# A change to a kernel

A Trainium2 kernel in Tile for eight cores. Each change is traced through the code before it is run; then its result is given, and at the end why.

## The inputs

From the reference program:

~~~python
D_MODEL = 1024
BATCH = 1
SEQ = 2048
DEPTH = 1
CTX_LEN = 256
GRID_W = 64
D_FOURIER = 512
N_FOURIER_GROUPS = 4
FOURIER_GROUP = D_FOURIER // N_FOURIER_GROUPS
D_RET = 512
N_RET_HEADS = 4
RET_HEAD_DIM = D_RET // N_RET_HEADS
D_MIX = D_FOURIER + D_RET
IN_SPLITS = (D_FOURIER, 2 * D_FOURIER, 2 * D_FOURIER + D_RET,
             2 * D_FOURIER + 2 * D_RET, 2 * D_FOURIER + 3 * D_RET)
D_IN = 2 * D_FOURIER + 4 * D_RET
RET_CHUNK = 128
ROPE_BASE = 10000.0
QK_SCALE = RET_HEAD_DIM ** -0.5
EPS = 1e-6
kernel_name = "hymba_fnet_retnet_prefix_dit_block"
_drawn_inputs = setup_float32
def setup_float32(seed: int = 0) -> dict:
    key = jax.random.key(0)
    ks = jax.random.split(key, 16)
    n = jax.random.normal
    base_gamma = 1.0 - 2.0 ** (-5.0 - np.arange(N_RET_HEADS, dtype=np.float32))
    base_logit = jnp.asarray(np.log(base_gamma / (1.0 - base_gamma)), jnp.float32)
    return {
        "x": n(ks[0], (BATCH, SEQ, D_MODEL), jnp.float32),
        "c": n(ks[1], (BATCH, D_MODEL), jnp.float32),
        "ctx": n(ks[2], (BATCH, CTX_LEN, D_MODEL), jnp.float32),
        "c_ctx": n(ks[3], (D_MODEL,), jnp.float32),
        "w_ada": n(ks[4], (DEPTH, D_MODEL, 3 * D_MODEL), jnp.float32) * (0.5 * D_MODEL ** -0.5),
        "b_ada": n(ks[5], (DEPTH, 3 * D_MODEL), jnp.float32) * 0.01,
        "g_pre": 1.0 + 0.02 * n(ks[6], (DEPTH, D_MODEL), jnp.float32),
        "g_post": 1.0 + 0.02 * n(ks[7], (DEPTH, D_MODEL), jnp.float32),
        "w_in": n(ks[8], (DEPTH, D_MODEL, D_IN), jnp.float32) * D_MODEL ** -0.5,
        "w_fourier": n(ks[9], (DEPTH, N_FOURIER_GROUPS, FOURIER_GROUP, FOURIER_GROUP), jnp.float32) * FOURIER_GROUP ** -0.5,
        "decay_logit": base_logit[None, None, :] + 0.05 * n(ks[10], (DEPTH, 2, N_RET_HEADS), jnp.float32),
        "ret_gn_gain": 1.0 + 0.02 * n(ks[11], (DEPTH, D_RET), jnp.float32),
        "w_out": n(ks[12], (DEPTH, D_MIX, D_MODEL), jnp.float32) * D_MIX ** -0.5,
    }
def setup_float32(seed=0):
    import zlib
    import numpy as np
    out = dict(_drawn_inputs(seed))
    spreads = {}
    factors = {'b_ada': 4.183, 'g_pre': 5.489, 'g_post': 8.0, 'ret_gn_gain': 8.0}
    for name, (base, spread) in spreads.items():
        noise = np.random.default_rng([zlib.crc32(name.encode()), seed]).standard_normal(out[name].shape)
        drawn = base * np.exp(spread * noise) if base else spread * noise
        out[name] = __import__('jax').numpy.asarray(drawn.astype(out[name].dtype))
    for name, factor in factors.items():
        out[name] = (out[name] * factor).astype(out[name].dtype)
    return out
def setup_inputs():
    return {k: jnp.asarray(v).astype(jnp.bfloat16) for k, v in setup_float32(0).items()}
~~~

## The kernel

This version passes the check below.

~~~python
import math
import numpy as np
import ml_dtypes
from concourse import mybir, bass
from concourse.libnrt import PhysicalAddress, get_dma_mask_from_physical, logical_to_physical_core_id
BF = mybir.dt.bfloat16
F32 = mybir.dt.float32
ACT = mybir.ActivationFunctionType
ALU = mybir.AluOpType
ENG = mybir.EngineType
GROUP = [list(range(8))]
EPS = 1e-6
DEPTH = 3
def input_shard_spec():
    ax = ("core_a", "core_b", "hbm")
    return {"w_ada": (None, None, ax), "b_ada": (None, ax), "x": (None, ax, None)}
def _consts():
    bf = ml_dtypes.bfloat16
    p = np.arange(128)
    dft = np.zeros((8, 128, 8, 2, 2, 128), np.float32)
    for r in range(8):
        for par in range(2):
            n = 128 * np.arange(8)[:, None, None] + p[None, :, None]
            ang = 2 * np.pi * ((n * (256 * r + 2 * p + par)[None, None, :]) % 2048) / 2048
            dft[r, :, :, par, 0, :] = np.cos(ang).transpose(1, 0, 2)
            dft[r, :, :, par, 1, :] = np.sin(ang).transpose(1, 0, 2)
    inv = 10000.0 ** (-np.arange(32, dtype=np.float32) / 32)
    rot = np.zeros((8, 128, 2, 2, 128), np.float32)
    for r in range(8):
        for t in range(2):
            pos = 256 * r + 128 * t + p
            ar = (pos // 64)[:, None] * inv[None, :]
            ac = (pos % 64)[:, None] * inv[None, :]
            rot[r, :, t, 0, :] = np.concatenate([np.cos(ar), np.cos(ar), np.cos(ac), np.cos(ac)], 1)
            rot[r, :, t, 1, :] = np.concatenate([-np.sin(ar), np.sin(ar), -np.sin(ac), np.sin(ac)], 1)
    a128 = 2 * np.pi * ((p[:, None] * p[None, :]) % 128) / 128
    cm = np.concatenate([np.eye(128), np.cos(a128) / 512, -np.sin(a128) / 512], 1)
    d = p[None, :] - p[:, None]
    cols = np.stack([127 - p, p, 255 - p, p, 127 - p, 128 + p], 1)
    cd = np.concatenate([np.maximum(d, 0), np.maximum(-d, 0),
                         np.broadcast_to(p + 1, (128, 128)), np.broadcast_to(128 - p, (128, 128)), cols], 1)
    return dft.reshape(8, 128, 4096).astype(bf), rot.reshape(8, 128, 512).astype(bf), np.concatenate([cm, cd], 1).astype(bf)
def kernel(tc, ins, outs):
    nc = tc.nc
    x, ctx = ins["x"][0], ins["ctx"][0]
    w_ada, b_ada = ins["w_ada"][0], ins["b_ada"][0]
    w_in, w_out = ins["w_in"][0], ins["w_out"][0]
    out = outs[0][0]
    dft_np, rot_np, cm_np = _consts()
    dft_d = nc.inline_tensor(dft_np, name="dft_tab")
    rot_d = nc.inline_tensor(rot_np, name="rot_tab")
    cm_d = nc.inline_tensor(cm_np, name="cm_tab")
    pid = nc.partition_id()
    hd = pid // 2
    with tc.sbuf_pool(name="sb", bufs=1) as sb, tc.sbuf_pool(name="wk", bufs=2) as wk, \
            tc.psum_pool(name="ps", bufs=1) as ps, \
            tc.manual_schedule(engines={ENG.PE, ENG.Activation, ENG.DVE, ENG.Pool, ENG.SP}):
        def pa(name, shape=(128, 512), dt=F32):
            return ps.tile(list(shape), dt, name=name, tag="a", bufs=4)
        def pt(name, shape, dt=BF):
            return ps.tile(list(shape), dt, name=name, tag="t", bufs=2)
        cs = sb.tile([128, 8, 2], BF, name="cs")
        cst = sb.tile([128, 2, 8], BF, name="cst")
        wa = sb.tile([128, 8, 384], BF, name="wa", tag="s1")
        cm = sb.tile([128, 384 + 518], BF, name="cm")
        vrow = sb.tile([32, 128], BF, name="vrow")
        dl = sb.tile([128, 2, 4], BF, name="dl")
        xt = sb.tile([128, 2, 1024], BF, name="xt")
        ct = sb.tile([128, 2, 1024], BF, name="ct", tag="ct")
        wpair = [sb.tile([128, 2, 8, 512], BF, name="w%d" % i, tag="w%d" % i) for i in range(3)]
        W_V, W_K, W_F, W_Q, W_FG, W_RG = (wpair[0][:, 0], wpair[0][:, 1], wpair[1][:, 0], wpair[1][:, 1],
                                          wpair[2][:, 0], wpair[2][:, 1])
        wo = sb.tile([128, 8, 1024], BF, name="wo")
        wc = sb.tile([128, 8, 192], BF, name="wc")
        dft = sb.tile([128, 8, 2, 256], BF, name="dft")
        rot = sb.tile([128, 2, 2, 128], BF, name="rot")
        wf = sb.tile([128, 4, 128], BF, name="wf")
        eps = sb.tile([128, 1], F32, name="eps")
        lnsc = sb.tile([128, 1], F32, name="lnsc")
        warm = sb.tile([128, 1], F32, name="warm")
        nc.vector.memset(vrow[:], 0.0)
        nc.vector.memset(eps[:], EPS)
        mhalf = sb.tile([128, 2], F32, name="mhalf")
        nc.vector.memset(mhalf[:], -0.5)
        nc.vector.memset(lnsc[:], -0.5 * math.log(128.0))
        nc.scalar.dma_start(out=cst[:, 0, :], in_=ins["c"][0].rearrange("(p j) -> p j", p=128))
        nc.scalar.dma_start(out=cst[:, 1, :], in_=ins["c_ctx"].rearrange("(p j) -> p j", p=128))
        nc.scalar.activation(warm[:], eps[:], ACT.Exp)
        inflight = []
        def load(o, i):
            dma = nc.sync.dma_start(out=o, in_=i)
            if len(inflight) >= DEPTH + 3:
                tc.add_manual_dep(dma.ins, inflight[-DEPTH].ins.name,
                                  mybir.DependencyInfo(mybir.DependencyClass.Sync, mybir.DependencyReason.DATA))
            inflight.append(dma)
        wav = w_ada.rearrange("(p j) n -> p j n", p=128)
        load(wa[:, 0:4], wav[:, 0:4])
        load(wa[:, 4:8], wav[:, 4:8])
        load(cm[:], cm_d[:, :])
        nc.gpsimd.dma_start(out=vrow[20:23, :], in_=b_ada.rearrange("(a f) -> a f", f=128))
        nc.gpsimd.dma_start(out=vrow[0:8, :], in_=ins["g_pre"][0].rearrange("(a f) -> a f", f=128))
        nc.gpsimd.dma_start(out=vrow[8:16, :], in_=ins["g_post"][0].rearrange("(a f) -> a f", f=128))
        nc.gpsimd.dma_start(out=vrow[16:20, :], in_=ins["ret_gn_gain"][0].rearrange("(a f) -> a f", f=128))
        nc.gpsimd.dma_start(out=dl[:].rearrange("p a b -> p (a b)"),
                            in_=ins["decay_logit"][0].rearrange("a b -> (a b)").partition_broadcast(128))
        load(xt[:], x.rearrange("(t p) d -> p t d", p=128))
        win = w_in.rearrange("(k p) n -> p k n", p=128)
        def load_w(o, col):
            for h in range(2):
                load(o[:, 4 * h:4 * h + 4], win[:, 4 * h:4 * h + 4, col:col + 512])
        load_w(W_V, 2048)
        load(rot[:].rearrange("p a b c -> p (a b c)"), rot_d[bass.ds(pid, 1)][0])
        load_w(W_K, 1536)
        load_w(W_F, 0)
        load(ct[:], ctx.rearrange("(t p) d -> p t d", p=128))
        load(wc[:, :, 0:128], win[:, :, bass.ds(hd * 128 + 1536, 128)])
        load(wc[:, :, 128:192], win[:, :, bass.ds(pid * 64 + 2048, 64)])
        load_w(W_Q, 1024)
        load_w(W_FG, 512)
        load_w(W_RG, 2560)
        load(wf[:], ins["w_fourier"][0].rearrange("g c d -> c g d"))
        for h in range(2):
            load(dft[:, 4 * h:4 * h + 4].rearrange("p a b c -> p (a b c)"), dft_d[bass.ds(pid, 1), :, 2048 * h:2048 * h + 2048][0])
        wov = w_out.rearrange("(k p) n -> p k n", p=128)
        for h in range(4):
            load(wo[:, 2 * h:2 * h + 2], wov[:, 2 * h:2 * h + 2])
        ident = cm[:, 0:128]
        D0 = 384
        csf = sb.tile([128, 2, 8], F32, name="csf")
        nc.scalar.activation(csf[:], cst[:], ACT.Exp, scale=-1.0)
        nc.vector.tensor_scalar(csf[:], csf[:], 1.0, None, ALU.add)
        nc.vector.reciprocal(csf[:], csf[:])
        nc.vector.tensor_tensor(cs[:].rearrange("p j c -> p c j"), csf[:], cst[:], ALU.mult)
        ada_ps = pa("ada_ps", (128, 3, 2))
        for j in range(8):
            for b in range(3):
                nc.tensor.matmul(ada_ps[:, b, :], wa[:, j, 128 * b:128 * b + 128], cs[:, j, :], start=j == 0 and b == 0, stop=j == 7,
                                 skip_group_check=True)
        vps = pt("vps", (128, 32))
        nc.tensor.transpose(vps[:], vrow[:], ident[0:32, 0:32])
        vc = sb.tile([128, 32], F32, name="vc")
        nc.vector.tensor_copy(vc[:], vps[:])
        ada = sb.tile([128, 3, 2], F32, name="ada")
        nc.vector.tensor_tensor(ada[:], ada_ps[:], vc[:, 20:23].unsqueeze(2).to_broadcast([128, 3, 2]), ALU.add)
        def row_stats(src, name):
            ss = sb.tile([128, 2], F32, name=name + "ss")
            xn = sb.tile([128, 2, 1024], BF, name=name + "xn", tag="xn")
            j0 = wk.tile([128, 1024], BF, name="j0", tag="junk", bufs=1)
            j1 = wk.tile([128, 1024], BF, name="j1", tag="junk2", bufs=1)
            nc.scalar.activation(j0[:], src[:, 0, :], ACT.Square, scale=1.0 / 32, accum_out=ss[:, 0:1])
            nc.vector.scalar_tensor_tensor(j1[:], src[:, 1, :], 1.0 / 1024, src[:, 1, :], ALU.mult, ALU.mult, accum_out=ss[:, 1:2])
            nc.gpsimd.tensor_scalar(ss[:], ss[:], EPS, None, ALU.add)
            nc.gpsimd.tensor_tensor(ss[:], ss[:], mhalf[:], ALU.pow)
            for t in range(2):
                nc.vector.tensor_scalar(xn[:, t, :], src[:, t, :], ss[:, t:t + 1], None, ALU.mult)
            return xn
        def flip(xn):
            tps = []
            for q in range(2):
                tp = pt("tp", (128, 4, 256))
                for i in range(4):
                    for t in range(2):
                        k = 4 * q + i
                        nc.tensor.transpose(tp[:, i, 128 * t:128 * t + 128], xn[:, t, 128 * k:128 * k + 128], ident)
                tps.append(tp)
            return tps
        def modulate(tps, which, name):
            hT = sb.tile([128, 8, 256], BF, name=name, tag=name)
            for k in range(8):
                tp = tps[k // 4][:, k % 4, :]
                if k % 2 == 0:
                    nc.vector.tensor_scalar(hT[:, k, :], tp, smul[:, k, which:which + 1], sadd[:, k, which:which + 1],
                                            ALU.mult, ALU.add)
                else:
                    nc.scalar.activation(hT[:, k, :], tp, ACT.Identity, bias=sadd[:, k, which:which + 1],
                                         scale=smul[:, k, which:which + 1])
            return hT
        xn = row_stats(xt, "x")
        adall = sb.tile([128, 8, 6], F32, name="adall")
        with tc.collective(replica_groups=GROUP, shared_outs=[adall[:]], sems=1) as cc:
            inc = cc.remote_dma_broadcast_einops(adall[:], ada[:].rearrange("p a b -> p (a b)"), remote_sem=cc.sems[0],
                                                 repeat="R p f -> S p R f")
            cc.wait_inc(cc.sems[0], inc, acquire=[adall[:]])
        tps = flip(xn)
        lg = sb.tile([128, 2, 4], F32, name="lg")
        lt = sb.tile([128, 2, 4], F32, name="lt")
        nc.vector.tensor_scalar(lg[:], dl[:], 0.0, None, ALU.min)
        nc.vector.tensor_scalar(lt[:], dl[:], 0.0, None, ALU.max)
        nc.vector.tensor_tensor(lt[:], lg[:], lt[:], ALU.subtract)
        nc.scalar.activation(lt[:], lt[:], ACT.Exp)
        nc.scalar.activation(lt[:], lt[:], ACT.Ln, bias=1.0)
        nc.vector.tensor_tensor(lg[:], lg[:], lt[:], ALU.subtract)
        kd = sb.tile([128, 2, 4], F32, name="kd")
        nc.vector.tensor_tensor(kd[:], lg[:], cm[:, D0 + 512:D0 + 514].unsqueeze(2).to_broadcast([128, 2, 4]), ALU.mult)
        nc.scalar.activation(kd[:], kd[:], ACT.Exp)
        av = adall[:].rearrange("p r (b c) -> p (r b) c", c=2)
        smul = sb.tile([128, 8, 2], F32, name="smul")
        sadd = sb.tile([128, 8, 2], F32, name="sadd")
        nc.vector.scalar_tensor_tensor(smul[:], av[:, 8:16, :], 1.0, vc[:, 0:8].unsqueeze(2).to_broadcast([128, 8, 2]),
                                       ALU.add, ALU.mult)
        nc.vector.tensor_copy(sadd[:], av[:, 0:8, :])
        gcol = sb.tile([128, 8], BF, name="gcol")
        hT = modulate(tps, 0, "hT")
        nc.vector.tensor_tensor(gcol[:], av[:, 16:24, 0], vc[:, 8:16], ALU.mult)
        own = sb.tile([128, 2], F32, name="own")
        nc.gpsimd.tensor_copy(own[:].unsqueeze(2), lg[:, :, bass.ds(hd, 1)])
        marg = sb.tile([128, 3, 4, 128], F32, name="marg", tag="s2")
        mtmp = sb.tile([128, 4, 128], F32, name="mtmp")
        def bh(col):
            return cm[:, D0 + col:D0 + col + 128].unsqueeze(1).to_broadcast([128, 4, 128])
        def lb(d):
            return lg[:, d, :].unsqueeze(2).to_broadcast([128, 4, 128])
        nc.gpsimd.tensor_tensor(marg[:, 0], bh(0), lb(0), ALU.mult)
        nc.gpsimd.tensor_tensor(mtmp[:], bh(128), lb(1), ALU.mult)
        nc.gpsimd.tensor_tensor(marg[:, 0], marg[:, 0], mtmp[:], ALU.add)
        nc.gpsimd.tensor_tensor(marg[:, 1], bh(256), lb(0), ALU.mult)
        nc.gpsimd.tensor_tensor(marg[:, 2], bh(384), lb(1), ALU.mult)
        def project(w, t, name):
            pp = pa(name)
            for k in range(8):
                nc.tensor.matmul(pp[:], hT[:, k, 128 * t:128 * t + 128], w[:, k, :], start=k == 0, stop=k == 7)
            return pp
        vb = sb.tile([128, 2, 512], BF, name="vb")
        vs = sb.tile([128, 2, 4, 2, 2, 64], BF, name="vs")
        for t in range(2):
            vp = project(W_V, t, "vp")
            nc.scalar.copy(vb[:, t, :], vp[:])
            for d in range(2):
                nc.vector.tensor_tensor(vs[:, t, :, :, d, :], vb[:, t, :].rearrange("p (h e c) -> p h e c", h=4, e=2),
                                        kd[:, d, :].unsqueeze(2).unsqueeze(3).to_broadcast([128, 4, 2, 64]), ALU.mult)
        def rotary(w, t, r):
            qp = project(w, t, "qp")
            qb = wk.tile([128, 512], BF, name="qb", tag="qb")
            nc.scalar.copy(qb[:], qp[:])
            t1 = wk.tile([128, 512], BF, name="t1", tag="t1")
            t2 = wk.tile([128, 512], BF, name="t2", tag="t2")
            nc.vector.tensor_tensor(t1[:].rearrange("p (h d) -> p h d", h=4), qb[:].rearrange("p (h d) -> p h d", h=4),
                                    rot[:, t, 0, :].unsqueeze(1).to_broadcast([128, 4, 128]), ALU.mult)
            tv = t2[:].rearrange("p (h a s i) -> p h a s i", h=4, a=2, s=2)
            qv = qb[:].rearrange("p (h a s i) -> p h a s i", h=4, a=2, s=2)
            sv = rot[:, t, 1, :].rearrange("p (a s i) -> p a s i", a=2, s=2)
            for s in range(2):
                nc.vector.tensor_tensor(tv[:, :, :, s, :], qv[:, :, :, 1 - s, :],
                                        sv[:, :, s, :].unsqueeze(1).to_broadcast([128, 4, 2, 32]), ALU.mult)
            nc.vector.tensor_tensor(r[:, t, :], t1[:], t2[:], ALU.add)
        kr = sb.tile([128, 2, 512], BF, name="kr")
        for t in range(2):
            rotary(W_K, t, kr)
        f = sb.tile([128, 2, 512], BF, name="f")
        sb1 = sb.tile([128, 8, 2, 128], BF, name="sb1", tag="sbx")
        fp = project(W_F, 0, "fp")
        nc.scalar.copy(f[:, 0, :], fp[:])
        for t in range(2):
            for hp in range(2):
                sp = pa("sp", (128, 2, 256))
                for i in range(2):
                    h = 2 * hp + i
                    nc.tensor.matmul(sp[:, i, :], kr[:, t, 128 * h:128 * h + 128],
                                     vs[:, t, h].rearrange("p a b c -> p (a b c)"), start=True, stop=True)
                dst = sb1[:, 4 * hp:4 * hp + 4, t, :]
                srcv = sp[:].rearrange("p i (e c) -> p (i e) c", e=2)
                if hp == 0:
                    nc.scalar.copy(dst, srcv)
                else:
                    nc.vector.tensor_copy(dst, srcv)
        cn = row_stats(ct, "c")
        rb1 = sb.tile([128, 8, 2, 128], BF, name="rb1", tag="rbx")
        with tc.collective(replica_groups=GROUP, shared_outs=[rb1[:]], sems=1) as cc:
            inc = cc.remote_dma_broadcast_einops(rb1[:].rearrange("p r a b -> p r (a b)"), sb1[:].rearrange("p r a b -> p r (a b)"),
                                                 remote_sem=cc.sems[0], rearrange="R p S f -> S p R f")
            cc.wait_inc(cc.sems[0], inc, acquire=[rb1[:]])
        fp = project(W_F, 1, "fp")
        nc.scalar.copy(f[:, 1, :], fp[:])
        fe = sb.tile([128, 8, 2, 512], BF, name="fe")
        with tc.collective(replica_groups=GROUP, shared_outs=[fe[:]], sems=1) as cc:
            inc = cc.remote_dma_broadcast_einops(fe[:].rearrange("p r a b -> p r (a b)"), f[:].rearrange("p a b -> p (a b)"),
                                                 remote_sem=cc.sems[0], repeat="R p f -> S p R f")
            cc.wait_inc(cc.sems[0], inc, acquire=[fe[:]])
        kdc = sb.tile([128, 2, 2], F32, name="kdc")
        nc.vector.tensor_tensor(kdc[:], cm[:, D0 + 514:D0 + 518].rearrange("p (a b) -> p a b", a=2),
                                own[:].unsqueeze(1).to_broadcast([128, 2, 2]), ALU.mult)
        nc.scalar.activation(kdc[:], kdc[:], ACT.Exp)
        gam = sb.tile([128, 2], F32, name="gam")
        nc.scalar.activation(gam[:], own[:], ACT.Exp, scale=128.0)
        a1 = sb.tile([128, 2, 64, 16], F32, name="a1")
        c1 = sb.tile([128, 2, 64, 16], F32, name="c1", tag="s2")
        for d in range(2):
            nc.gpsimd.tensor_copy(a1[:, d].rearrange("p e c -> p (e c)"), gam[:, d:d + 1].to_broadcast([128, 1024]))
        nc.gpsimd.memset(a1[:, 0, :, 0], 0.0)
        nc.gpsimd.memset(a1[:, 1, :, 15], 0.0)
        ctps = flip(cn)
        hcT = modulate(ctps, 1, "hcT")
        kvc = sb.tile([128, 2, 256], BF, name="kvc")
        for t in range(2):
            cp = pa("cp", (128, 192))
            for k in range(8):
                nc.tensor.matmul(cp[:], hcT[:, k, 128 * t:128 * t + 128], wc[:, k, :], start=k == 0, stop=k == 7)
            nc.scalar.copy(kvc[:, t, 0:128], cp[:, 0:128])
            nc.vector.tensor_tensor(kvc[:, t, 128:256].rearrange("p (d e) -> p d e", d=2),
                                    cp[:, 128:192].unsqueeze(1).to_broadcast([128, 2, 64]),
                                    kdc[:, t, :].unsqueeze(2).to_broadcast([128, 2, 64]), ALU.mult)
        dec = sb.tile([128, 3, 4, 128], BF, name="dec")
        nc.scalar.activation(dec[:], marg[:], ACT.Exp, bias=lnsc[:])
        qr = sb.tile([128, 2, 512], BF, name="qr")
        rotary(W_Q, 0, qr)
        stp = pa("stp", (128, 2, 64))
        for t in range(2):
            nc.tensor.matmul(stp[:].rearrange("p d e -> p (d e)"), kvc[:, t, 0:128], kvc[:, t, 128:256], start=t == 0, stop=t == 1)
        sb2 = sb.tile([128, 16, 2, 64], BF, name="sb2", tag="sbx")
        so = sb.tile([128, 2, 64, 16], BF, name="so", tag="s1")
        r1 = rb1[:].rearrange("p r t (d e) -> p d e (r t)", d=2)
        nc.vector.tensor_copy(c1[:, 0, :, 0], stp[:, 0, :])
        nc.vector.tensor_copy(c1[:, 1, :, 15], stp[:, 1, :])
        nc.scalar.copy(c1[:, 0, :, 1:16], r1[:, 0, :, 0:15])
        nc.gpsimd.tensor_copy(c1[:, 1, :, 0:15], r1[:, 1, :, 1:16])
        fl = [[q[:, d].rearrange("p e c -> p (e c)") for q in (so, a1, c1)] for d in range(2)]
        nc.vector.tensor_tensor_scan(*fl[0], 0.0, ALU.mult, ALU.add)
        nc.vector.tensor_tensor_scan(*[q[:, ::-1] for q in fl[1]], 0.0, ALU.mult, ALU.add)
        nc.scalar.copy(sb2[:, :, 0, :].rearrange("p c e -> p e c"), so[:, 0])
        nc.gpsimd.tensor_copy(sb2[:, :, 1, :].rearrange("p c e -> p e c"), so[:, 1])
        rb2 = sb.tile([128, 8, 2, 128], BF, name="rb2", tag="rbx")
        with tc.collective(replica_groups=GROUP, shared_outs=[rb2[:]], sems=1) as cc:
            inc = cc.remote_dma_broadcast_einops(rb2[:].rearrange("p r a b -> p r (a b)"),
                                                 sb2[:].rearrange("p (r t) d e -> p r (t d e)", t=2),
                                                 remote_sem=cc.sems[0], rearrange="R p S f -> S p R f")
            cc.wait_inc(cc.sems[0], inc, acquire=[rb2[:]])
        rotary(W_Q, 1, qr)
        gtab = sb.tile([128, 1024], BF, name="gtab")
        for i in range(2):
            gt = pa("gt")
            for j in range(4):
                k = 4 * i + j
                nc.tensor.matmul(gt[:, 128 * j:128 * j + 128], gcol[:, k:k + 1].to_broadcast([128, 128]), ident, start=True, stop=True)
            nc.scalar.copy(gtab[:, 512 * i:512 * i + 512], gt[:])
        qT = sb.tile([128, 2, 3, 4, 128], BF, name="qT")
        kT = sb.tile([128, 2, 4, 128], BF, name="kT")
        for t in range(2):
            kp = pt("kp", (128, 4, 128))
            for h in range(4):
                nc.tensor.transpose(kp[:, h, :], kr[:, t, 128 * h:128 * h + 128], ident)
            nc.scalar.copy(kT[:, t], kp[:])
        sg = sb.tile([128, 8, 256], BF, name="sg")
        def gate(half, w):
            for m in range(2):
                gp = pa("gp", (128, 2, 256))
                for i in range(2):
                    c = 128 * (2 * m + i)
                    for k in range(8):
                        nc.tensor.matmul(gp[:, i, :], w[:, k, c:c + 128], hT[:, k, :], start=k == 0, stop=k == 7)
                b = 4 * half + 2 * m
                nc.scalar.activation(sg[:, b:b + 2, :], gp[:], ACT.Silu)
                if half == 1:
                    for i in range(2):
                        nc.vector.tensor_scalar(sg[:, b + i, :], sg[:, b + i, :], vc[:, 16 + 2 * m + i:17 + 2 * m + i], None, ALU.mult)
        gate(0, W_FG)
        for t in range(2):
            kp = pt("kp", (128, 4, 128))
            for h in range(4):
                nc.tensor.transpose(kp[:, h, :], qr[:, t, 128 * h:128 * h + 128], ident)
            nc.scalar.copy(qT[:, t, 0], kp[:])
            for d in range(2):
                nc.vector.tensor_tensor(qT[:, t, 1 + d], qT[:, t, 0], dec[:, 1 + d], ALU.mult)
        gate(1, W_RG)
        sT = sb.tile([128, 2, 4, 128], BF, name="sT")
        for t in range(2):
            scp = pa("scp", (128, 4, 128))
            for h in range(4):
                nc.tensor.matmul(scp[:, h, :], kT[:, t, h, :], qT[:, t, 0, h, :], start=True, stop=True)
            nc.vector.tensor_tensor(sT[:, t], scp[:], dec[:, 0], ALU.mult)
        fs = sb.tile([128, 2, 8, 512], BF, name="fs", tag="w0")
        fa = fe[:, 0:4].rearrange("p r t c -> p (r t) c")
        fb = fe[:, 4:8].rearrange("p r t c -> p (r t) c")
        nc.vector.tensor_tensor(fs[:, 0], fa, fb, ALU.add)
        nc.gpsimd.tensor_tensor(fs[:, 1, 0:4], fa[:, 0:4], fb[:, 0:4], ALU.subtract)
        nc.vector.tensor_tensor(fs[:, 1, 4:8], fa[:, 4:8], fb[:, 4:8], ALU.subtract)
        zT = sb.tile([128, 8, 256], BF, name="zT", tag="hcT")
        ab = sb.tile([128, 2, 4, 128], BF, name="ab")
        for i in range(2):
            abp = pa("abp")
            nc.tensor.matmul(abp[:], cm[:, 128 + 128 * i:256 + 128 * i], wf[:].rearrange("p g d -> p (g d)"), start=True, stop=True)
            nc.scalar.copy(ab[:, i].rearrange("p g d -> p (g d)"), abp[:])
        pcs = {}
        def fourier(g):
            eo = pa("eo", (128, 2, 2, 128))
            for par in range(2):
                for T in range(8):
                    nc.tensor.matmul(eo[:, par].rearrange("p c l -> p (c l)"), fs[:, par, T, 128 * g:128 * g + 128], dft[:, T, par, :],
                                     start=T == 0, stop=T == 7)
            pc = wk.tile([128, 2, 2, 128], BF, name="pc", tag="pc")
            nc.scalar.copy(pc[:].rearrange("p c a l -> p a c l"), eo[:])
            pcs[g] = pc
        def fourier_out(g):
            pc = pcs[g]
            yp = pa("yp", (128, 2, 128))
            for i in range(2):
                nc.tensor.matmul(yp[:].rearrange("p a l -> p (a l)"), ab[:, i, g, :], pc[:, i].rearrange("p a l -> p (a l)"), start=i == 0, stop=i == 1)
            nc.vector.tensor_tensor(zT[:, g, :].rearrange("p (l a) -> p a l", a=2), yp[:],
                                    sg[:, g, :].rearrange("p (l a) -> p a l", a=2), ALU.mult)
        ons = {}
        def ret_out(t):
            op = pa("op", (128, 4, 128))
            for h in range(4):
                nc.tensor.matmul(op[:, h, :], sT[:, t, h, :], vb[:, t, 128 * h:128 * h + 128], start=True, stop=False)
                for d in range(2):
                    nc.tensor.matmul(op[:, h, :].rearrange("p (a b) -> p a b", a=2), qT[:, t, 1 + d, h, :],
                                     rb2[:, 2 * h:2 * h + 2, t, 64 * d:64 * d + 64], start=False, stop=d == 1)
            st = wk.tile([128, 4, 6], F32, name="st", tag="st")
            mv = wk.tile([128, 4, 2], F32, name="mv", tag="mv")
            for h in range(4):
                nc.vector.bn_stats(st[:, h, :], op[:, h, :])
                nc.vector.bn_aggr(mv[:, h, :], st[:, h, :])
            rs = wk.tile([128, 4], F32, name="rs", tag="rs")
            nc.scalar.activation(rs[:], mv[:, :, 1], ACT.Sqrt, bias=eps[:])
            nc.vector.reciprocal(rs[:], rs[:])
            on = wk.tile([128, 4, 128], BF, name="on", tag="on")
            for h in range(4):
                nc.vector.tensor_scalar(on[:, h, :], op[:, h, :], mv[:, h, 0:1], rs[:, h:h + 1], ALU.subtract, ALU.mult)
            ons[t] = on
        def ret_flip(t):
            otp = pt("otp", (128, 4, 128))
            for h in range(4):
                nc.tensor.transpose(otp[:, h, :], ons[t][:, h, :], ident)
            nc.vector.tensor_tensor(zT[:, 4:8, 128 * t:128 * t + 128], otp[:], sg[:, 4:8, 128 * t:128 * t + 128], ALU.mult)
        fourier(0)
        fourier(1)
        fourier_out(0)
        ret_out(0)
        fourier(2)
        fourier_out(1)
        ret_out(1)
        fourier(3)
        fourier_out(2)
        ret_flip(0)
        ret_flip(1)
        fourier_out(3)
        o = sb.tile([128, 2, 1024], BF, name="o", tag="ct")
        oe = [sb.tile([128, 8, 1024], BF, name="oe%d" % i, tag="w%d" % i) for i in range(2)]
        for t in range(2):
            yps = ps.tile([128, 2, 512], F32, name="yps", tag="y", bufs=1)
            for i in range(2):
                for k in range(8):
                    nc.tensor.matmul(yps[:, i, :], zT[:, k, 128 * t:128 * t + 128], wo[:, k, 512 * i:512 * i + 512],
                                     start=k == 0, stop=k == 7)
            ms = wk.tile([128, 2], F32, name="ms", tag="ms")
            junk = wk.tile([128, 1024], BF, name="junk", tag="junk", bufs=1)
            yt = sb.tile([128, 2, 512], F32, name="yt", tag="s2")
            for i in range(2):
                nc.scalar.activation(junk[:, 512 * i:512 * i + 512], yps[:, i, :], ACT.Square, scale=1.0 / 32, accum_out=ms[:, i:i + 1])
                nc.vector.tensor_tensor(yt[:, i], yps[:, i, :], gtab[:, 512 * i:512 * i + 512], ALU.mult)
            nc.vector.tensor_tensor(ms[:, 0:1], ms[:, 0:1], ms[:, 1:2], ALU.add)
            nc.scalar.activation(ms[:, 0:1], ms[:, 0:1], ACT.Sqrt, bias=eps[:])
            nc.vector.reciprocal(ms[:, 0:1], ms[:, 0:1])
            nc.vector.scalar_tensor_tensor(o[:, t, :], yt[:].rearrange("p a b -> p (a b)"), ms[:, 0:1], xt[:, t, :], ALU.mult, ALU.add)
            with tc.collective(replica_groups=GROUP, shared_outs=[oe[t][:]], sems=1, alternate_barrier_sems=True) as cc:
                for arm in tc.SwitchCoreId([ENG.Pool, ENG.SP]):
                    r = arm.logical % 8
                    ph0 = logical_to_physical_core_id(arm.logical - r, arm.node_id_4, trn_type="TRN2")
                    pa0 = PhysicalAddress.from_phys(ph0)
                    mask = get_dma_mask_from_physical(arm.pa.phys, ph0)
                    cc.remote_dma(oe[t][:, r, :], o[:, t, :], remote_sem=cc.sems[0], pid=pa0.pnc, routing_id=pa0.rid,
                                  dma_engine_mask=mask)
                    if r == 0:
                        cc.wait_inc(cc.sems[0], 16 * 4 + 8 * 4, acquire=[oe[t][:]])
                        for q in range(8):
                            row = 256 * q + 128 * t
                            nc.sync.dma_start(out=out[row:row + 128, :], in_=oe[t][:, q, :])
~~~

## The check

Each version is built for the chip and then run in the instruction-level simulator with its race detector on. The run must end, and the outputs must be finite and agree with the reference within bounds. A version can fail by a data race, a semaphore race, a deadlock, NaN or inf, wrong values, a read of memory that it has not written, or a refusal by the build. The simulator fills memory that was never written with NaN and refuses most reads of bytes that still belong to an earlier tile. Tile gives a tile its slot at its first write; tiles of one tag take their slots in the order in which the code first writes them, while other ready work may be reordered; a deadlock over slots is found when the kernel is built.

## Change 1, to the kernel above

~~~diff
--- before.py
+++ after.py
@@ -1,3 +1,4 @@
+import contextlib
 import math
 import numpy as np
 import ml_dtypes
@@ -50,8 +51,6 @@
     dft_d = nc.inline_tensor(dft_np, name="dft_tab")
     rot_d = nc.inline_tensor(rot_np, name="rot_tab")
     cm_d = nc.inline_tensor(cm_np, name="cm_tab")
-    pid = nc.partition_id()
-    hd = pid // 2
     with tc.sbuf_pool(name="sb", bufs=1) as sb, tc.sbuf_pool(name="wk", bufs=2) as wk, \
             tc.psum_pool(name="ps", bufs=1) as ps, \
             tc.manual_schedule(engines={ENG.PE, ENG.Activation, ENG.DVE, ENG.Pool, ENG.SP}):
@@ -78,22 +77,40 @@
         eps = sb.tile([128, 1], F32, name="eps")
         lnsc = sb.tile([128, 1], F32, name="lnsc")
         warm = sb.tile([128, 1], F32, name="warm")
+        adall = sb.tile([128, 8, 6], F32, name="adall")
+        rb1 = sb.tile([128, 8, 2, 128], BF, name="rb1")
+        rb2 = sb.tile([128, 8, 2, 128], BF, name="rb2")
+        fe = sb.tile([128, 8, 2, 512], BF, name="fe")
+        idt = sb.tile([128, 128], BF, name="idt")
+        zz = sb.tile([128, 512], BF, name="zz")
+        mhalf = sb.tile([128, 2], F32, name="mhalf")
+        stack = contextlib.ExitStack()
+        ccx = stack.enter_context(tc.collective(replica_groups=GROUP, shared_outs=[adall[:], rb1[:], fe[:], rb2[:]], sems=4))
+        nc.vector.memset(zz[:], 0.0)
         nc.vector.memset(vrow[:], 0.0)
         nc.vector.memset(eps[:], EPS)
-        mhalf = sb.tile([128, 2], F32, name="mhalf")
         nc.vector.memset(mhalf[:], -0.5)
         nc.vector.memset(lnsc[:], -0.5 * math.log(128.0))
         nc.scalar.dma_start(out=cst[:, 0, :], in_=ins["c"][0].rearrange("(p j) -> p j", p=128))
         nc.scalar.dma_start(out=cst[:, 1, :], in_=ins["c_ctx"].rearrange("(p j) -> p j", p=128))
         nc.scalar.activation(warm[:], eps[:], ACT.Exp)
         inflight = []
-        def load(o, i):
+        regs = {}
+        def load(o, i, after=None):
             dma = nc.sync.dma_start(out=o, in_=i)
-            if len(inflight) >= DEPTH + 3:
-                tc.add_manual_dep(dma.ins, inflight[-DEPTH].ins.name,
-                                  mybir.DependencyInfo(mybir.DependencyClass.Sync, mybir.DependencyReason.DATA))
+            deps = []
+            if len(inflight) >= DEPTH + 6:
+                deps.append(inflight[-DEPTH].ins.name)
+            if after is not None:
+                deps.append(after.ins.name)
+            for d in deps:
+                tc.add_manual_dep(dma.ins, d, mybir.DependencyInfo(mybir.DependencyClass.Sync, mybir.DependencyReason.DATA))
             inflight.append(dma)
         wav = w_ada.rearrange("(p j) n -> p j n", p=128)
+        xv = x.rearrange("(t p) d -> p t d", p=128)
+        for t in range(2):
+            load(xt[:, t], xv[:, t])
+        load(idt[:], cm_d[:, 0:128])
         load(wa[:, 0:4], wav[:, 0:4])
         load(wa[:, 4:8], wav[:, 4:8])
         load(cm[:], cm_d[:, :])
@@ -101,47 +118,46 @@
         nc.gpsimd.dma_start(out=vrow[0:8, :], in_=ins["g_pre"][0].rearrange("(a f) -> a f", f=128))
         nc.gpsimd.dma_start(out=vrow[8:16, :], in_=ins["g_post"][0].rearrange("(a f) -> a f", f=128))
         nc.gpsimd.dma_start(out=vrow[16:20, :], in_=ins["ret_gn_gain"][0].rearrange("(a f) -> a f", f=128))
-        nc.gpsimd.dma_start(out=dl[:].rearrange("p a b -> p (a b)"),
-                            in_=ins["decay_logit"][0].rearrange("a b -> (a b)").partition_broadcast(128))
-        load(xt[:], x.rearrange("(t p) d -> p t d", p=128))
+        nc.gpsimd.dma_start(out=dl[:].rearrange("p a b -> p (a b)"), in_=ins["decay_logit"][0].rearrange("a b -> (a b)").partition_broadcast(128))
+        gpid = nc.gpsimd.partition_id()
+        ghd = gpid // 2
         win = w_in.rearrange("(k p) n -> p k n", p=128)
-        def load_w(o, col):
+        def load_w(o, col, after=None, halves=(0, 1)):
+            for h in halves:
+                load(o[:, 4 * h:4 * h + 4], win[:, 4 * h:4 * h + 4, col:col + 512], after if h == 0 or len(halves) == 1 else None)
+        load_w(W_V, 2048, halves=(0,))
+        def loads_a(ada_done):
+            load_w(W_V, 2048, ada_done, halves=(1,))
+            pid = nc.sync.partition_id()
+            regs["pid"], hd = pid, pid // 2
+            load(rot[:].rearrange("p a b c -> p (a b c)"), rot_d[bass.ds(pid, 1)][0])
+            load_w(W_K, 1536)
+            load_w(W_F, 0)
+            load(ct[:], ctx.rearrange("(t p) d -> p t d", p=128))
+            load(wc[:, :, 0:128], win[:, :, bass.ds(hd * 128 + 1536, 128)])
+            load(wc[:, :, 128:192], win[:, :, bass.ds(pid * 64 + 2048, 64)])
+        def loads_b(states_done):
+            load_w(W_Q, 1024, states_done)
+        def loads_c(f_done):
+            load_w(W_FG, 512, f_done)
+            load_w(W_RG, 2560)
+            load(wf[:], ins["w_fourier"][0].rearrange("g c d -> c g d"))
             for h in range(2):
-                load(o[:, 4 * h:4 * h + 4], win[:, 4 * h:4 * h + 4, col:col + 512])
-        load_w(W_V, 2048)
-        load(rot[:].rearrange("p a b c -> p (a b c)"), rot_d[bass.ds(pid, 1)][0])
-        load_w(W_K, 1536)
-        load_w(W_F, 0)
-        load(ct[:], ctx.rearrange("(t p) d -> p t d", p=128))
-        load(wc[:, :, 0:128], win[:, :, bass.ds(hd * 128 + 1536, 128)])
-        load(wc[:, :, 128:192], win[:, :, bass.ds(pid * 64 + 2048, 64)])
-        load_w(W_Q, 1024)
-        load_w(W_FG, 512)
-        load_w(W_RG, 2560)
-        load(wf[:], ins["w_fourier"][0].rearrange("g c d -> c g d"))
-        for h in range(2):
-            load(dft[:, 4 * h:4 * h + 4].rearrange("p a b c -> p (a b c)"), dft_d[bass.ds(pid, 1), :, 2048 * h:2048 * h + 2048][0])
-        wov = w_out.rearrange("(k p) n -> p k n", p=128)
-        for h in range(4):
-            load(wo[:, 2 * h:2 * h + 2], wov[:, 2 * h:2 * h + 2])
-        ident = cm[:, 0:128]
+                load(dft[:, 4 * h:4 * h + 4].rearrange("p a b c -> p (a b c)"), dft_d[bass.ds(regs["pid"], 1), :, 2048 * h:2048 * h + 2048][0])
+            wov = w_out.rearrange("(k p) n -> p k n", p=128)
+            for h in range(4):
+                load(wo[:, 2 * h:2 * h + 2], wov[:, 2 * h:2 * h + 2])
+        def filler(n):
+            fl = ps.tile([128, 512], F32, name="fl", tag="y", bufs=2)
+            for _ in range(n):
+                nc.tensor.matmul(fl[:], zz[:, 0:128], zz[:], start=True, stop=True)
+        ident = idt[:]
         D0 = 384
         csf = sb.tile([128, 2, 8], F32, name="csf")
         nc.scalar.activation(csf[:], cst[:], ACT.Exp, scale=-1.0)
         nc.vector.tensor_scalar(csf[:], csf[:], 1.0, None, ALU.add)
         nc.vector.reciprocal(csf[:], csf[:])
         nc.vector.tensor_tensor(cs[:].rearrange("p j c -> p c j"), csf[:], cst[:], ALU.mult)
-        ada_ps = pa("ada_ps", (128, 3, 2))
-        for j in range(8):
-            for b in range(3):
-                nc.tensor.matmul(ada_ps[:, b, :], wa[:, j, 128 * b:128 * b + 128], cs[:, j, :], start=j == 0 and b == 0, stop=j == 7,
-                                 skip_group_check=True)
-        vps = pt("vps", (128, 32))
-        nc.tensor.transpose(vps[:], vrow[:], ident[0:32, 0:32])
-        vc = sb.tile([128, 32], F32, name="vc")
-        nc.vector.tensor_copy(vc[:], vps[:])
-        ada = sb.tile([128, 3, 2], F32, name="ada")
-        nc.vector.tensor_tensor(ada[:], ada_ps[:], vc[:, 20:23].unsqueeze(2).to_broadcast([128, 3, 2]), ALU.add)
         def row_stats(src, name):
             ss = sb.tile([128, 2], F32, name=name + "ss")
             xn = sb.tile([128, 2, 1024], BF, name=name + "xn", tag="xn")
@@ -175,24 +191,36 @@
                     nc.scalar.activation(hT[:, k, :], tp, ACT.Identity, bias=sadd[:, k, which:which + 1],
                                          scale=smul[:, k, which:which + 1])
             return hT
+        filler(8)
         xn = row_stats(xt, "x")
-        adall = sb.tile([128, 8, 6], F32, name="adall")
-        with tc.collective(replica_groups=GROUP, shared_outs=[adall[:]], sems=1) as cc:
-            inc = cc.remote_dma_broadcast_einops(adall[:], ada[:].rearrange("p a b -> p (a b)"), remote_sem=cc.sems[0],
-                                                 repeat="R p f -> S p R f")
-            cc.wait_inc(cc.sems[0], inc, acquire=[adall[:]])
         tps = flip(xn)
         lg = sb.tile([128, 2, 4], F32, name="lg")
         lt = sb.tile([128, 2, 4], F32, name="lt")
+        kd = sb.tile([128, 2, 4], F32, name="kd")
         nc.vector.tensor_scalar(lg[:], dl[:], 0.0, None, ALU.min)
         nc.vector.tensor_scalar(lt[:], dl[:], 0.0, None, ALU.max)
         nc.vector.tensor_tensor(lt[:], lg[:], lt[:], ALU.subtract)
         nc.scalar.activation(lt[:], lt[:], ACT.Exp)
         nc.scalar.activation(lt[:], lt[:], ACT.Ln, bias=1.0)
         nc.vector.tensor_tensor(lg[:], lg[:], lt[:], ALU.subtract)
-        kd = sb.tile([128, 2, 4], F32, name="kd")
+        ada_ps = pa("ada_ps", (128, 3, 2))
+        for j in range(8):
+            for b in range(3):
+                nc.tensor.matmul(ada_ps[:, b, :], wa[:, j, 128 * b:128 * b + 128], cs[:, j, :], start=j == 0 and b == 0, stop=j == 7,
+                                 skip_group_check=True)
+        vps = pt("vps", (128, 32))
+        nc.tensor.transpose(vps[:], vrow[:], ident[0:32, 0:32])
+        vc = sb.tile([128, 32], F32, name="vc")
+        nc.vector.tensor_copy(vc[:], vps[:])
+        ada = sb.tile([128, 3, 2], F32, name="ada")
+        ada_done = nc.vector.tensor_tensor(ada[:], ada_ps[:], vc[:, 20:23].unsqueeze(2).to_broadcast([128, 3, 2]), ALU.add)
         nc.vector.tensor_tensor(kd[:], lg[:], cm[:, D0 + 512:D0 + 514].unsqueeze(2).to_broadcast([128, 2, 4]), ALU.mult)
         nc.scalar.activation(kd[:], kd[:], ACT.Exp)
+        loads_a(ada_done)
+        inc = ccx.remote_dma_broadcast_einops(adall[:], ada[:].rearrange("p a b -> p (a b)"), remote_sem=ccx.sems[0],
+                                              repeat="R p f -> S p R f")
+        ccx.wait_inc(ccx.sems[0], inc, acquire=[adall[:]])
+        filler(6)
         av = adall[:].rearrange("p r (b c) -> p (r b) c", c=2)
         smul = sb.tile([128, 8, 2], F32, name="smul")
         sadd = sb.tile([128, 8, 2], F32, name="sadd")
@@ -203,7 +231,7 @@
         hT = modulate(tps, 0, "hT")
         nc.vector.tensor_tensor(gcol[:], av[:, 16:24, 0], vc[:, 8:16], ALU.mult)
         own = sb.tile([128, 2], F32, name="own")
-        nc.gpsimd.tensor_copy(own[:].unsqueeze(2), lg[:, :, bass.ds(hd, 1)])
+        nc.gpsimd.tensor_copy(own[:].unsqueeze(2), lg[:, :, bass.ds(ghd, 1)])
         marg = sb.tile([128, 3, 4, 128], F32, name="marg", tag="s2")
         mtmp = sb.tile([128, 4, 128], F32, name="mtmp")
         def bh(col):
@@ -222,9 +250,13 @@
             return pp
         vb = sb.tile([128, 2, 512], BF, name="vb")
         vs = sb.tile([128, 2, 4, 2, 2, 64], BF, name="vs")
-        for t in range(2):
-            vp = project(W_V, t, "vp")
-            nc.scalar.copy(vb[:, t, :], vp[:])
+        vps = [pa("vp") for t in range(2)]
+        for hf in range(2):
+            for t in range(2):
+                for k in range(4 * hf, 4 * hf + 4):
+                    nc.tensor.matmul(vps[t][:], hT[:, k, 128 * t:128 * t + 128], W_V[:, k, :], start=k == 0, stop=k == 7)
+        for t in range(2):
+            nc.scalar.copy(vb[:, t, :], vps[t][:])
             for d in range(2):
                 nc.vector.tensor_tensor(vs[:, t, :, :, d, :], vb[:, t, :].rearrange("p (h e c) -> p h e c", h=4, e=2),
                                         kd[:, d, :].unsqueeze(2).unsqueeze(3).to_broadcast([128, 4, 2, 64]), ALU.mult)
@@ -244,10 +276,11 @@
                                         sv[:, :, s, :].unsqueeze(1).to_broadcast([128, 4, 2, 32]), ALU.mult)
             nc.vector.tensor_tensor(r[:, t, :], t1[:], t2[:], ALU.add)
         kr = sb.tile([128, 2, 512], BF, name="kr")
-        for t in range(2):
-            rotary(W_K, t, kr)
+        rotary(W_K, 0, kr)
+        rotary(W_K, 1, kr)
         f = sb.tile([128, 2, 512], BF, name="f")
         sb1 = sb.tile([128, 8, 2, 128], BF, name="sb1", tag="sbx")
+        cn = row_stats(ct, "c")
         fp = project(W_F, 0, "fp")
         nc.scalar.copy(f[:, 0, :], fp[:])
         for t in range(2):
@@ -262,20 +295,17 @@
                 if hp == 0:
                     nc.scalar.copy(dst, srcv)
                 else:
-                    nc.vector.tensor_copy(dst, srcv)
-        cn = row_stats(ct, "c")
-        rb1 = sb.tile([128, 8, 2, 128], BF, name="rb1", tag="rbx")
-        with tc.collective(replica_groups=GROUP, shared_outs=[rb1[:]], sems=1) as cc:
-            inc = cc.remote_dma_broadcast_einops(rb1[:].rearrange("p r a b -> p r (a b)"), sb1[:].rearrange("p r a b -> p r (a b)"),
-                                                 remote_sem=cc.sems[0], rearrange="R p S f -> S p R f")
-            cc.wait_inc(cc.sems[0], inc, acquire=[rb1[:]])
+                    states_done = nc.vector.tensor_copy(dst, srcv)
+        loads_b(states_done)
         fp = project(W_F, 1, "fp")
-        nc.scalar.copy(f[:, 1, :], fp[:])
-        fe = sb.tile([128, 8, 2, 512], BF, name="fe")
-        with tc.collective(replica_groups=GROUP, shared_outs=[fe[:]], sems=1) as cc:
-            inc = cc.remote_dma_broadcast_einops(fe[:].rearrange("p r a b -> p r (a b)"), f[:].rearrange("p a b -> p (a b)"),
-                                                 remote_sem=cc.sems[0], repeat="R p f -> S p R f")
-            cc.wait_inc(cc.sems[0], inc, acquire=[fe[:]])
+        f_done = nc.scalar.copy(f[:, 1, :], fp[:])
+        loads_c(f_done)
+        inc = ccx.remote_dma_broadcast_einops(rb1[:].rearrange("p r a b -> p r (a b)"), sb1[:].rearrange("p r a b -> p r (a b)"),
+                                              remote_sem=ccx.sems[1], rearrange="R p S f -> S p R f")
+        inc2 = ccx.remote_dma_broadcast_einops(fe[:].rearrange("p r a b -> p r (a b)"), f[:].rearrange("p a b -> p (a b)"),
+                                               remote_sem=ccx.sems[2], repeat="R p f -> S p R f")
+        ccx.wait_inc(ccx.sems[1], inc, acquire=[rb1[:]])
+        ctps = flip(cn)
         kdc = sb.tile([128, 2, 2], F32, name="kdc")
         nc.vector.tensor_tensor(kdc[:], cm[:, D0 + 514:D0 + 518].rearrange("p (a b) -> p a b", a=2),
                                 own[:].unsqueeze(1).to_broadcast([128, 2, 2]), ALU.mult)
@@ -288,7 +318,6 @@
             nc.gpsimd.tensor_copy(a1[:, d].rearrange("p e c -> p (e c)"), gam[:, d:d + 1].to_broadcast([128, 1024]))
         nc.gpsimd.memset(a1[:, 0, :, 0], 0.0)
         nc.gpsimd.memset(a1[:, 1, :, 15], 0.0)
-        ctps = flip(cn)
         hcT = modulate(ctps, 1, "hcT")
         kvc = sb.tile([128, 2, 256], BF, name="kvc")
         for t in range(2):
@@ -318,12 +347,12 @@
         nc.vector.tensor_tensor_scan(*[q[:, ::-1] for q in fl[1]], 0.0, ALU.mult, ALU.add)
         nc.scalar.copy(sb2[:, :, 0, :].rearrange("p c e -> p e c"), so[:, 0])
         nc.gpsimd.tensor_copy(sb2[:, :, 1, :].rearrange("p c e -> p e c"), so[:, 1])
-        rb2 = sb.tile([128, 8, 2, 128], BF, name="rb2", tag="rbx")
-        with tc.collective(replica_groups=GROUP, shared_outs=[rb2[:]], sems=1) as cc:
-            inc = cc.remote_dma_broadcast_einops(rb2[:].rearrange("p r a b -> p r (a b)"),
-                                                 sb2[:].rearrange("p (r t) d e -> p r (t d e)", t=2),
-                                                 remote_sem=cc.sems[0], rearrange="R p S f -> S p R f")
-            cc.wait_inc(cc.sems[0], inc, acquire=[rb2[:]])
+        inc = ccx.remote_dma_broadcast_einops(rb2[:].rearrange("p r a b -> p r (a b)"),
+                                              sb2[:].rearrange("p (r t) d e -> p r (t d e)", t=2),
+                                              remote_sem=ccx.sems[3], rearrange="R p S f -> S p R f")
+        ccx.wait_inc(ccx.sems[2], inc2, acquire=[fe[:]])
+        ccx.wait_inc(ccx.sems[3], inc, acquire=[rb2[:]])
+        stack.close()
         rotary(W_Q, 1, qr)
         gtab = sb.tile([128, 1024], BF, name="gtab")
         for i in range(2):
@@ -421,46 +450,46 @@
             for h in range(4):
                 nc.tensor.transpose(otp[:, h, :], ons[t][:, h, :], ident)
             nc.vector.tensor_tensor(zT[:, 4:8, 128 * t:128 * t + 128], otp[:], sg[:, 4:8, 128 * t:128 * t + 128], ALU.mult)
+        ret_out(0)
         fourier(0)
+        ret_out(1)
         fourier(1)
         fourier_out(0)
-        ret_out(0)
+        ret_flip(0)
         fourier(2)
         fourier_out(1)
-        ret_out(1)
+        ret_flip(1)
         fourier(3)
         fourier_out(2)
-        ret_flip(0)
-        ret_flip(1)
         fourier_out(3)
         o = sb.tile([128, 2, 1024], BF, name="o", tag="ct")
         oe = [sb.tile([128, 8, 1024], BF, name="oe%d" % i, tag="w%d" % i) for i in range(2)]
         for t in range(2):
-            yps = ps.tile([128, 2, 512], F32, name="yps", tag="y", bufs=1)
-            for i in range(2):
-                for k in range(8):
-                    nc.tensor.matmul(yps[:, i, :], zT[:, k, 128 * t:128 * t + 128], wo[:, k, 512 * i:512 * i + 512],
-                                     start=k == 0, stop=k == 7)
             ms = wk.tile([128, 2], F32, name="ms", tag="ms")
             junk = wk.tile([128, 1024], BF, name="junk", tag="junk", bufs=1)
             yt = sb.tile([128, 2, 512], F32, name="yt", tag="s2")
             for i in range(2):
-                nc.scalar.activation(junk[:, 512 * i:512 * i + 512], yps[:, i, :], ACT.Square, scale=1.0 / 32, accum_out=ms[:, i:i + 1])
-                nc.vector.tensor_tensor(yt[:, i], yps[:, i, :], gtab[:, 512 * i:512 * i + 512], ALU.mult)
+                yps = pa("yps")
+                for j, k in enumerate((4, 5, 6, 7, 0, 1, 2, 3)):
+                    nc.tensor.matmul(yps[:], zT[:, k, 128 * t:128 * t + 128], wo[:, k, 512 * i:512 * i + 512],
+                                     start=j == 0, stop=j == 7)
+                nc.scalar.activation(junk[:, 512 * i:512 * i + 512], yps[:], ACT.Square, scale=1.0 / 32, accum_out=ms[:, i:i + 1])
+                nc.vector.tensor_tensor(yt[:, i], yps[:], gtab[:, 512 * i:512 * i + 512], ALU.mult)
             nc.vector.tensor_tensor(ms[:, 0:1], ms[:, 0:1], ms[:, 1:2], ALU.add)
             nc.scalar.activation(ms[:, 0:1], ms[:, 0:1], ACT.Sqrt, bias=eps[:])
             nc.vector.reciprocal(ms[:, 0:1], ms[:, 0:1])
             nc.vector.scalar_tensor_tensor(o[:, t, :], yt[:].rearrange("p a b -> p (a b)"), ms[:, 0:1], xt[:, t, :], ALU.mult, ALU.add)
-            with tc.collective(replica_groups=GROUP, shared_outs=[oe[t][:]], sems=1, alternate_barrier_sems=True) as cc:
+            with tc.collective(replica_groups=GROUP, shared_outs=[oe[t][:]], sems=8, alternate_barrier_sems=True) as cc:
                 for arm in tc.SwitchCoreId([ENG.Pool, ENG.SP]):
                     r = arm.logical % 8
-                    ph0 = logical_to_physical_core_id(arm.logical - r, arm.node_id_4, trn_type="TRN2")
-                    pa0 = PhysicalAddress.from_phys(ph0)
-                    mask = get_dma_mask_from_physical(arm.pa.phys, ph0)
-                    cc.remote_dma(oe[t][:, r, :], o[:, t, :], remote_sem=cc.sems[0], pid=pa0.pnc, routing_id=pa0.rid,
+                    def core(q):
+                        return logical_to_physical_core_id(arm.logical - r + q, arm.node_id_4, trn_type="TRN2")
+                    pa0 = PhysicalAddress.from_phys(core(0))
+                    mask = get_dma_mask_from_physical(arm.pa.phys, core(0))
+                    cc.remote_dma(oe[t][:, r, :], o[:, t, :], remote_sem=cc.sems[r], pid=pa0.pnc, routing_id=pa0.rid,
                                   dma_engine_mask=mask)
                     if r == 0:
-                        cc.wait_inc(cc.sems[0], 16 * 4 + 8 * 4, acquire=[oe[t][:]])
-                        for q in range(8):
+                        for q in (0, 1, 2, 4, 5, 3, 6, 7):
+                            cc.wait_inc(cc.sems[q], bin(get_dma_mask_from_physical(core(q), core(0))).count("1"), acquire=[oe[t][:, q, :]])
                             row = 256 * q + 128 * t
                             nc.sync.dma_start(out=out[row:row + 128, :], in_=oe[t][:, q, :])
~~~

### Trace

1. The hunks in order.
- Import of `contextlib`; global `pid`/`hd` removed.
- Up-front tiles `adall`, `rb1`, `rb2` (tag `rbx` gone), `fe`, `idt`, `zz`, and one collective `ccx` with four semaphores; `mhalf` moved; `load` gains `after`, and its wait on `inflight[-DEPTH]` now begins at `DEPTH + 6` loads; `xt` loaded in halves; `idt` loaded from `cm_d[:, 0:128]`.
- `gpid`/`ghd` on Pool; `loads_a`, `loads_b`, `loads_c` on SP; `filler` with PSUM tag `y`, bufs 2; `ident = idt[:]`; the `ada_ps`, `vps`, `vc`, `ada` block removed from here.
- `filler(8)`, `row_stats(xt)`, `flip(xn)`, the `lg`/`lt` chain, then the `ada_ps`/`vps`/`vc`/`ada` block, `kd`, `loads_a`, broadcast on `sems[0]`, `filler(6)`.
- `own` uses `ghd`; the W_V projections interleave by halves of k.
- `row_stats(ct)` earlier; `rb1` and `fe` broadcasts on `sems[1]` and `sems[2]`; `flip(cn)` earlier; `rb2` on `sems[3]`, waits, `stack.close()`.
- Order of `ret_out`/`fourier`/`ret_flip`; `yps` moves to tag `a`; final collectives with `sems=8`, waited per core.

2. PSUM space. Tag `a` has 4 slots of [128, 512] fp32, 2 KiB each, so 4 banks. Tag `t` has 2 slots, the largest being (128, 4, 256) bf16, 4 × 256 × 2 = 2048 bytes, so 2 banks. Tag `y` was one tile of 4 KiB, and is now 2 slots of 2 KiB. 4 + 2 + 2 = 8 banks, which the Trainium skill's PSUM page gives per partition. It fits.

3. SBUF growth: `rb1`/`rb2` apart add 4096 bytes, `idt` 256, `zz` 1024; 5376 in all. The large tiles of the old version come to about 199.7 KB and the small ones to about 1.5 KB, so the new total is near 206,500 bytes. The Trainium skill's SBUF page leaves about 208 KiB, 212,992 bytes, so over 6 KB is spare.

4. New names. `idt` is written by `load(idt[:], cm_d[:, 0:128])` before the transposes read it. `zz` is written by `nc.vector.memset(zz[:], 0.0)` before `filler` reads it. `fl` is only written, with `start=True, stop=True`, and nothing reads it. The list `vps = [pa("vp") ...]` reuses a Python name after `vc` has been copied, so it only rebinds. `regs["pid"]` is set in `loads_a` and read in `loads_c`, called later.

5. Can the SP waits stall forever through their own edges? The second half of W_V waits on `ada_done`, which needs `wa`, `cs`, `vrow`, `idt`; all of these loads are issued earlier. W_Q waits on `states_done`, whose inputs W_V, W_K and `rot`, and the earlier `ct`, are in `loads_a`. `loads_c` waits on `f_done`, which needs W_F and `hT`. So SP blocks nothing it feeds, provided `ada_done` itself can run. That condition is taken up next.

6. Tag `t` around the moved block, with `bufs=2` from `ps.tile(list(shape), dt, name=name, tag="t", bufs=2)`, a line that the diff leaves alone. In the new order:
- `tps = flip(xn)`: trip q = 0 makes `tp` number 1, first written by `nc.tensor.transpose(tp[:, i, ...])`; it takes slot 0. Trip q = 1 makes `tp` number 2; it takes slot 1. Both go into the list and are returned.
- then `vps = pt("vps", (128, 32))`, first written by `nc.tensor.transpose(vps[:], vrow[:], ident[0:32, 0:32])`. It is the third tile of tag `t`, and needs one of the two slots freed.

Who reads `tp` 1 and `tp` 2? Only `hT = modulate(tps, 0, "hT")`, k = 0 to 3 from `tps[0]` and k = 4 to 7 from `tps[1]`. A slot is free only after those reads.

7. Could `modulate` run before `vps` is written? Its instructions read `smul[:, k, which:which + 1]` and `sadd`. `smul` is made from `av[:, 8:16, :]` and `vc[:, 0:8]`; `sadd` from `av[:, 0:8, :]`. `vc` is written by `nc.vector.tensor_copy(vc[:], vps[:])`. `av` is a view of `adall`, filled by the broadcast of `ada`, and `ada` is `ada_ps` plus `vc[:, 20:23]`. So both operands go back to `vps`.

The chain closes: `vps` transpose waits for the release of `tp` 1; the release waits for `modulate`; `modulate` waits for `smul`; `smul` waits for `vc`; `vc` waits for the `vps` transpose.

8. Ways out, each tested. Could `vps` be written first by reordering? Tiles of one tag are first written in code order, and the code writes both `tp` tiles before `vps`; on PE too, the transposes of `flip` come first under `manual_schedule`. Could the smaller shape share a slot with a `tp`? A slot holds one live tile. Does another tag hold it? `pt` always gives `tag="t"`. In the old order `vps` was written and copied to `vc` before `flip`, so its slot was free by the second `tp`; that removal of order is what the change does. No escape is left.

9. The remaining places. `row_stats(ct)` takes tag `xn` after `flip(xn)` has read it, with that read earlier on PE; no cycle. `sb2` shares tag `sbx` with `sb1`, now inside one open collective; when the source of a remote send is released is not printed. `flip(cn)` comes after `modulate(tps, 0)`, so its slots would be free. `vps[0]` and `vps[1]` of the list take two of four `a` slots; `yps` in tag `a` is read promptly.

10. Final collectives: old total 16·4 + 8·4 = 96 on one semaphore; now each sender has `cc.sems[r]`, and core 0 waits the popcount of its mask. Popcounts of 16 for four senders and 8 for four would sum to 96, agreeing with the old constant; the mask function is not printed. Each out DMA reads only the acquired slice `oe[t][:, q, :]`.

11. Weighing. The cycle of steps 6 to 8 rests on printed lines alone, holds on every schedule and lies before any value is produced. It is a slot deadlock, which Tile should find when the kernel is built. The open point on `sb1`/`sb2` would come later. The forecast is a deadlock over the two slots of PSUM tag `t`, with `vps` waiting for tiles whose readers wait for `vps`.

Verdict before the run: it deadlocks (chance of passing: 2 in 100).

### Result

The version deadlocked.

~~~text
concourse.bass_interp.DeadlockException: Deadlock detected!
Tile vps_232 (needed by I-233, InstMatmult from kernel.py::212) is waiting for a slot of tag 't' of pool 'ps' (bufs=2); all of that tag's slots are held by tp_180, tp_189.
If the tiles on a line above must be live at the same time, raise bufs= for their tag or give some of them another tag.
Core 0, ins I-235, InstTensorCopy from kernel.py::214 deadlocked waiting for instruction I-233, InstMatmult from kernel.py::212 to complete in instruction I-235
Core 0, ins I-237, InstTensorTensor from kernel.py::216 deadlocked waiting for instruction I-235, InstTensorCopy from kernel.py::214 to complete in instruction I-237
Core 0, ins I-238, InstTensorTensor from kernel.py::217 deadlocked waiting for instruction I-237, InstTensorTensor from kernel.py::216 to start in instruction I-238
Core 0, ins I-239, InstActivation from kernel.py::218 deadlocked waiting for instruction I-238, InstTensorTensor from kernel.py::217 to complete in instruction I-239
Core 0, ins I-240, InstDMACopy from kernel.py::100 deadlocked waiting for instruction I-237, InstTensorTensor from kernel.py::216 to complete in instruction I-240
Core 0, ins I-242, InstTensorLoad from kernel.py::131 deadlocked waiting for instruction I-240, InstDMACopy from kernel.py::100 to start in instruction I-242
Core 0, ins I-243, InstDMACopy from kernel.py::100 deadlocked waiting for instruction I-242, InstTensorLoad from kernel.py::131 to start in instruction I-243
Core 0, ins I-244, InstDMACopy from kernel.py::100 deadlocked waiting for instruction I-243, InstDMACopy from kernel.py::100 to start in instruction I-244
Core 0, ins I-245, InstDMACopy from kernel.py::100 deadlocked waiting for instruction I-240, InstDMACopy from kernel.py::100 to complete in instruction I-245
Core 0, ins I-245, InstDMACopy from kernel.py::100 deadlocked waiting for instruction I-244, InstDMA
~~~

## Trying a fix

Steps 6 to 8 of the trace found this fault: `tp_180` and `tp_189` are the two tiles of `flip(xn)`, and `vps_232`, needed by I-233, is the third of tag `t`. I-235, the copy into `vc`, and I-237, which makes `ada`, wait behind it.

~~~diff
--- before.py
+++ after.py
@@ -209,5 +209,5 @@
                 nc.tensor.matmul(ada_ps[:, b, :], wa[:, j, 128 * b:128 * b + 128], cs[:, j, :], start=j == 0 and b == 0, stop=j == 7,
                                  skip_group_check=True)
-        vps = pt("vps", (128, 32))
+        vps = pa("vps", (128, 32), BF)
         nc.tensor.transpose(vps[:], vrow[:], ident[0:32, 0:32])
         vc = sb.tile([128, 32], F32, name="vc")
~~~

Tag `a` has four slots. `ada_ps` takes one and `vps` a second, both read before `modulate`, and the two `vp` tiles fit beside them. The bf16 tile holds 64 bytes per partition in a 2048-byte slot, so PSUM stays at 8 banks. The early `flip(xn)` stays. What remains is a hidden fault: `sb1` and `sb2` sharing tag `sbx` inside one collective, or the counts of the final semaphores. A pass is more likely. Chance of passing: 76 in 100.

The patched version passed the check.

The pass confirms that giving `vps` a slot of tag `a` cures the fault, and shows that the check finds none of the hidden faults that the forecast allowed for. It does not show how close the four slots come to running out; the patched version was not run on a chip. Apart from one slot of tag `a`, held until the copy into `vc`, nothing is given up: the early `flip(xn)` stays.

## Why change 1 failed

The rule comes from the check's text and from `pt`: tiles of one tag are first written in code order, and with `bufs=2` a third waits until one of two is released. Here the reader that would release one depends on the third. In the first kernel the same `pt` lines were safe, because `vps` was written and copied to `vc` before `flip`.

On a chip. The build stops while the instructions are being ordered, so no program exists and nothing reaches a chip.

The trace in hindsight. The forecast was right, and steps 6 to 8 decided it. They read the way back through `vc` and `modulate` from the code; the part of the message shown has the held slots and the waits that follow from I-233. One detail of step 5 is off: `loads_a` holds only the second half of W_V, and the first half is loaded before that call, so the step's conclusion is unchanged.

Step 3 holds on a recount without padding: 199,436 bytes of large tiles, 1,356 of small ones and 5,376 of growth make 206,168, which leaves about 6,650 of about 212,800.

The patched version's pass also settles, within the check, the doubts on `sb1`/`sb2` in step 9 and on the mask function in step 10, since it keeps both. Both turn on tool code that is not printed.

To carry over. When a block that writes a tile of a small tag is moved behind other tiles of that tag, list who frees those tiles and check whether that reader depends on the moved block's own result.
